# A change to a kernel

A Trainium2 kernel in raw Bass. Each change is traced through the code before it is run; then its result is given, and at the end why.

## The inputs

From the reference program:

~~~python
D_MODEL = 1024
BATCH = 1
SEQ = 256
DEPTH = 2
A_HEAD_DIM = 64
A_Q_HEADS = 8
A_KV_HEADS = 2
WINDOW = 128
ROPE_THETA = 10000.0
B_HEADS = 4
B_HEAD_DIM = 128
B_CONV = 4
B_CHUNK = 64
LRU_WIDTH = D_MODEL
LRU_BLOCKS = 4
LRU_CONV = 4
LRU_C = 8.0
D_FF = 4 * D_MODEL
A_Q_W = A_Q_HEADS * A_HEAD_DIM
A_KV_W = A_KV_HEADS * A_HEAD_DIM
B_W = B_HEADS * B_HEAD_DIM
HYB_SPLITS = (A_Q_W, A_KV_W, A_KV_W, 3 * B_W, B_W, B_HEADS, B_HEADS)
HYB_PROJ = A_Q_W + 2 * A_KV_W + 4 * B_W + 2 * B_HEADS
MIX_W = A_Q_W + B_W
N_HYB = (DEPTH + 1) // 2
N_REC = DEPTH // 2
DN_ALPHA = (2 * DEPTH) ** 0.25
DN_BETA = (8 * DEPTH) ** -0.25
LN_EPS = 1e-5
NORM_EPS = 1e-6
GRID_W = 64
CTX_LEN = 256
D_FF_2 = 4 * D_MODEL
N_MOD = 6
MLA_HEADS = 8
QK_NOPE = 64
QK_ROPE = 32
QK_DIM = QK_NOPE + QK_ROPE
V_DIM = 64
MLA_WIDTH = MLA_HEADS * V_DIM
Q_LORA = 256
KV_LORA = 128
AXIS_DIM = QK_ROPE // 2
Q_BLOCK = 128
SM_SCALE = 1.0 / math.sqrt(QK_DIM)
CONF_WIDTH = 256
CONF_K = 31
SC_WIDTH = 256
SC_K = 3
def setup_inputs(seed=0):
    out = dict(first_inputs(seed))
    for name, value in second_inputs(seed + 1).items():
        if name != "x":
            out[name + "_2"] = value
    return out
def setup_inputs(seed=0):
    import zlib
    import numpy as np
    out = dict(_drawn_inputs(seed))
    spreads = {}
    factors = {'hyb_sinks': 8.0,
     'hyb_a_log': 3.805,
     'hyb_norm_w': 8.0,
     'rec_conv_b': 3.165,
     'rec_b_a': 8.0,
     'rec_b_x': 8.0,
     'g_post_mix_2': 2.843,
     'g_post_mlp_2': 2.924,
     'g_q_2': 8.0,
     'g_kv_2': 3.548,
     'conf_dw_b_2': 7.486,
     'conf_ln_g_2': 4.164,
     'conf_ln_b_2': 8.0,
     'g_branch_2': 2.721}
    for name, (base, spread) in spreads.items():
        noise = np.random.default_rng([zlib.crc32(name.encode()), seed]).standard_normal(out[name].shape)
        drawn = base * np.exp(spread * noise) if base else spread * noise
        out[name] = __import__('jax').numpy.asarray(drawn.astype(out[name].dtype))
    for name, factor in factors.items():
        out[name] = (out[name] * factor).astype(out[name].dtype)
    return out
~~~

## The kernel

This version passes the check below. Parts that the changes do not touch are left out, as marked.

~~~python
import math
import numpy as np
import concourse.bass as bass
from concourse import mybir
F32 = mybir.dt.float32
F32R = mybir.dt.float32r
ALU = mybir.AluOpType
ACT = mybir.ActivationFunctionType
AX = mybir.AxisListType
P = 128
D = 1024
KT = D // P
SEQ = 256
CTX = 256
TB = SEQ + CTX
D_FF = 4096
DEPTH = 2
QUARTERS = D_FF // D
# ... lines 19 to 21 left out
A_DH = 64
A_HEADS = 8
B_HEADS = 4
# ... lines 25 to 28 left out
QK = 96
NOPE = 64
DV = 64
SM_SCALE = 1.0 / math.sqrt(QK)
# ... lines 33 to 35 left out
RAW_SLOTS = 8
SPLIT_SLOTS = 4
LEAD = SPLIT_SLOTS - 1
FIRST = 2
BANKS = 4
HYB_IN = 22
GATES = 4
# ... lines 43 to 57 stand in the diff
        _starts.append(len(UNIT_AT))
        for _ in range(_item):
            STREAM.append(("unit", len(UNIT_AT)))
            UNIT_AT.append(len(STREAM) - 1)
    else:
        MOD_RANGE[_item[0]] = range(len(MOD_AT), len(MOD_AT) + _item[1])
        for _ in range(_item[1]):
# ... lines 65 to 73 stand in the diff
    ("ln1_g", 2 * KT), ("ln1_b", 2 * KT), ("ln2_g", 2 * KT), ("ln2_b", 2 * KT),
    ("cond", 2 * KT), ("b_mod", DEPTH * N_MOD * KT),
    ("g_pre_mix", 2 * KT), ("g_post_mix", 2 * KT), ("g_pre_mlp", 2 * KT), ("g_post_mlp", 2 * KT),
    ("g_q", 4), ("g_kv", 2), ("conf_w", DEPTH * 2 * CONF_K), ("conf_b", 4), ("conf_g", 4), ("conf_beta", 4),
    ("sc_w", DEPTH * 2 * SC_K), ("g_branch", 2 * KT), ("tail", KT * 8),
]
PCOL, _at = {}, 0
for _name, _width in _PARAM_WIDTHS:
# ... lines 82 to 88 stand in the diff
    for name, width in widths:
        out[name] = at
        at += width
    return out, at
SCOL, N_SHARED = _columns(_SHARED)
HCOL, N_HYB = _columns(_HYB)
def program(nc, xT_in, ctxT_in, weights, params_in, shared_in, hyb_in, out):
    psum = nc.alloc_psum_tensor("psum", [P, 8, 512], F32)
    MODBANK = 7
    raw_ring = nc.alloc_sbuf_tensor("raw_ring", [P, RAW_SLOTS, D], F32)
    hi_ring = nc.alloc_sbuf_tensor("hi_ring", [P, SPLIT_SLOTS, D], F32R)
    lo_ring = nc.alloc_sbuf_tensor("lo_ring", [P, SPLIT_SLOTS, D], F32R)
    x = nc.alloc_sbuf_tensor("x", [P, KT, TB], F32)
    X_AT = (nc.sbuf_base + 31) // 32 * 32
    x_hi = nc.alloc_sbuf_tensor("x_hi", [P, KT, TB], F32R)
    x_lo = nc.alloc_sbuf_tensor("x_lo", [P, KT, TB], F32R)
    par = nc.alloc_sbuf_tensor("par", [P, N_PARAMS], F32)
    shared = nc.alloc_sbuf_tensor("shared", [P, N_SHARED], F32)
    ones = nc.alloc_sbuf_tensor("ones", [P, P], F32)
    eps = nc.alloc_sbuf_tensor("eps", [P, 2], F32)
    stat = nc.alloc_sbuf_tensor("stat", [P, TB], F32)
# ... lines 110 to 116 stand in the diff
    nc.alloc_sbuf_tensor("lam_place", [P, 6, KT], F32)
    SOFT_AT = (nc.sbuf_base + 31) // 32 * 32
    nc.alloc_sbuf_tensor("soft_place", [P, 4, 32], F32)
# ... lines 120 to 122 left out
    END = nc.sbuf_usable_end
# ... lines 124 to 167 left out
    h_o = h_gb[:, :, :].rearrange("p a b -> p (a b)").rearrange("p (h t) -> p h t", h=B_HEADS)
# ... lines 169 to 183 left out
    def pcol(name, i=0, n=1):
        return par[:, PCOL[name] + i:PCOL[name] + i + n]
    def hc(name, n=P, i=0):
        return h_const[:, HCOL[name] + i:HCOL[name] + i + n]
    def sc(name, n=P):
        return shared[:, SCOL[name]:SCOL[name] + n]
    ident = sc("ident")
    def bc(ap, n):
        return ap.unsqueeze(1).broadcast_to([P, n, ap.shape[1]])
    def bank(b, n=512):
        return psum[:, b, 0:n]
# ... lines 195 to 199 left out
    hi_ready, lo_ready, unit_done, mod_done = sem("hi_ready"), sem("lo_ready"), sem("unit_done"), sem("mod_done")
    drained = [sem(f"drained{b}") for b in range(BANKS)]
    x_loaded, shared_loaded, par_loaded, hyb_loaded, ctx_loaded = sem("x_loaded"), sem("shared_loaded"), sem("par_loaded"), sem("hyb_loaded"), sem("ctx_loaded")
    consts_set, split_hi, x_ready = sem("consts_set"), sem("split_hi"), sem("x_ready")
    pe_step, act_step, dve_step = sem("pe_step"), sem("act_step"), sem("dve_step")
    flags = {}
    def flag(name):
        if name not in flags:
            flags[name] = sem(name)
        return flags[name]
    class Link:
        def __init__(self, engine, step):
            self.engine, self.step, self.count = engine, step, 0
        def __call__(self, instruction):
            instruction.then_inc(self.step, 1)
            self.count += 1
            self.engine.wait_ge(self.step, self.count)
    now = {"exp": False}
    def exp_set():
        if not now["exp"]:
            nc.scalar.preload_act_table_set("natural_log_exp_and_others")
            now["exp"] = True
# ... lines 222 to 227 stand in the diff
                                hi_ring[:, u % SPLIT_SLOTS, :].bitcast(F32), ALU.subtract).then_inc(lo_ready, 1)
    def next_lo(dve, u):
        if u + LEAD < UNITS and u + LEAD not in AFTER_MODS:
            lo_split(dve, u + LEAD)
    def first_los(dve, u):
        for v in range(u, u + LEAD):
            lo_split(dve, v)
    def unit(pe, u, hi, lo, T, first=None, n=None, turn=None):
        n = u if n is None else n
        turn = u // BANKS if turn is None else turn
        pe.wait_ge(lo_ready, n + 1)
        if u >= BANKS:
            pe.wait_ge(drained[u % BANKS], turn)
        s = u % SPLIT_SLOTS
        for k in range(KT):
            if first:
                first(k)
            w_hi, w_lo = hi_ring[:, s, k * P:(k + 1) * P], lo_ring[:, s, k * P:(k + 1) * P]
            nc.tensor.matmul(bank(u % BANKS, T), w_hi, hi[:, k, 0:T], start=(k == 0), stop=False)
# ... lines 247 to 318 stand in the diff
        return h_small[:, i, a:b]
    def row2(i):
        return h_small[:, i, :].rearrange("p (t h) -> p t h", t=2)
# ... lines 322 to 327 left out
    def hyb_pe(pe):
# ... lines 329 to 335 left out
        for u in range(HYB_IN):
            unit(pe, u, x_hi, x_lo, SEQ, first=(lambda k: pe.wait_ge(x_ready, k + 1)) if u == 0 else None)
            if u == 5:
                pe.wait_ge(hyb_loaded, 16)
                pe.wait_ge(flag("g_ready"), 1)
                nc.tensor.matmul(psum[:, 4, 16:24], hc("tri"), row(G_STEP), start=True, stop=True).then_inc(flag("cumsum"), 1)
# ... lines 342 to 396 left out
        for level in range(1, len(DN_BLOCKS)):
# ... lines 398 to 448 left out
        last.then_inc(flag("o_sums"), 1)
        mods(pe, "o_sums")
        for f in range(2):
# ... lines 452 to 470 left out
            for t in range(4):
                h = f * 4 + t
                b = (h % 2) * A_DH
                o = psum[b:b + A_DH, 5 + h // 4, :].rearrange("p (n w) -> p n w", n=2)[:, (h // 2) % 2, :]
                v = [h_v[:, j, a:a + A_DH] for j in range(2)]
                nc.tensor.matmul(o[:, 0:P], v[0], h_pT[:, t, 0:P], start=True, stop=True)
# ... lines 477 to 490 stand in the diff
        exp_set()
        nc.scalar.activation(row(EXP_A, 0, 4), pcol("a_log", 0, 4), ACT.Exp).then_inc(flag("exp_abs"), 1)
        def silu(i):
            act.wait_ge(flag("conv_done"), i + 1)
            other_set()
            nc.scalar.activation(h_conv[:, i, :], h_conv[:, i, :], ACT.Silu).then_inc(flag("conv_silu"), 1)
# ... lines 497 to 501 left out
        def conv_rstd(n):
# ... lines 503 to 509 left out
            nc.scalar.activation(h_rs[:, :, :], h_rs[:, :, :], ACT.Exp, scale=-0.5).then_inc(flag("banks56_read"), 1)
        pending = []
        for u in range(HYB_IN):
            wait_unit(act, u)
            if u < HYB_TILES:
                nc.scalar.activation(h_pad[:, u, B_TAPS - 1:], bank(u % BANKS, SEQ), ACT.Copy).then_inc(drained[u % BANKS], 1)
                if 1 <= u <= 4:
                    silu(u - 1)
            elif u < 17:
                nc.scalar.activation(h_qk[:, u - 12, :], bank(u % BANKS, SEQ), ACT.Copy).then_inc(drained[u % BANKS], 1)
# ... lines 520 to 554 left out
        nc.scalar.activation(h_AT[:, :, :], cells(5, PAIRS, P), ACT.Copy).then_inc(flag("AT_ready"), 1)
        act.wait_ge(flag("qkT_ps"), 1)
        nc.scalar.activation(h_qkT[:, :, :], cells(3, PAIRS, P), ACT.Copy).then_inc(flag("qkT_ready"), 1)
        for level in range(1, len(DN_BLOCKS)):
            for dst, b, done, ready in ((h_Q, 0, "MT_ps", "MT_ready"), (h_TT, 5, "TT_ps", "TT_ready")):
                for part, half in enumerate(HALVES):
                    act.wait_ge(flag(done), 2 * level + part - 1)
                    nc.scalar.activation(dst[:, half[0]:half[-1] + 1, :], cells(b + part, PAIRS // 2, P), ACT.Copy).then_inc(flag(ready), 1)
        act.wait_ge(flag("u_ps"), 1)
        nc.scalar.activation(h_u[:, :, :], cells(0, PAIRS, P), ACT.Copy).then_inc(flag("u_ready"), 1)
        act.wait_ge(flag("S_ps"), 1)
        nc.scalar.activation(h_S[:, :, :], cells(3, 4, P), ACT.Copy).then_inc(flag("S_ready"), 1)
        act.wait_ge(flag("o_ps"), 1)
        nc.scalar.activation(h_sq[:, :, :], cells(5, 4, SEQ), ACT.Square).then_inc(flag("o_squares"), 1)
        act.wait_ge(flag("o_sums"), 1)
# ... lines 570 to 572 left out
        nc.scalar.activation(h_rs[:, :, :], h_rs[:, :, :], ACT.Exp, scale=-0.5).then_inc(flag("o_rstd"), 1)
        for f in range(2):
            act.wait_ge(flag("a_max"), f + 1)
            for i in range(8):
# ... lines 577 to 579 left out
                nc.scalar.activation(part, part, ACT.Exp, bias=h_soft[:, 1, i:i + 1],
                                     accum_out=h_soft[:, 2, i:i + 1]).then_inc(flag("a_exp"), 1)
            exp_set()
            nc.scalar.activation(h_soft[:, 3, :], h_soft[:, 3, :], ACT.Exp).then_inc(flag("a_exp"), 1)
# ... lines 584 to 591 stand in the diff
        link(nc.vector.memset(ones[:, :], 1.0))
        link(nc.vector.memset(eps[:, 0:1], LN_EPS))
        link(nc.vector.memset(cond[:, :, :], 0.0))
        nc.vector.memset(eps[:, 1:2], EPS).then_inc(consts_set, 1)
# ... lines 596 to 598 left out
        for k in range(KT):
            dve.wait_ge(split_hi, k + 1)
            nc.vector.tensor_tensor(x_lo[:, k, 0:SEQ], x[:, k, 0:SEQ], x_hi[:, k, 0:SEQ].bitcast(F32), ALU.subtract).then_inc(x_ready, 1)
# ... lines 602 to 695 left out
        for part in range(2):
            lower(1, part)
        for level in range(1, len(DN_BLOCKS)):
# ... lines 699 to 703 left out
            for part, half in enumerate(HALVES):
                dve.wait_ge(flag("TMT_ps"), 2 * level + part - 1)
                c = slice(half[0], half[-1] + 1)
                nc.vector.tensor_tensor(h_T[:, c, :], h_T[:, c, :], cells(2 + part, PAIRS // 2, P), ALU.subtract).then_inc(flag("T_ready"), 1)
# ... lines 708 to 714 left out
        nc.vector.tensor_tensor(h_vn[:, :, :], h_u[:, B_HEADS:, :], cells(4, 4, P), ALU.subtract).then_inc(flag("vn_ready"), 1)
# ... lines 716 to 718 left out
        nc.vector.tensor_tensor(h_o, cells(5, 4, SEQ), h_rs[:, :, :], ALU.mult).then_inc(flag("o_read"), 1)
        dve.wait_ge(flag("o_read"), 1)
        wait_drained(dve, HYB_IN - 1)
        nc.vector.scalar_tensor_tensor(h_o, h_o, pcol("norm_w"), h_z[:, :, :], ALU.mult, ALU.mult).then_inc(flag("o_gated"), 1)
        next_mods(dve, "o_sums")
        for f in range(2):
# ... lines 725 to 730 left out
            link(nc.vector.tensor_reduce(h_soft[:, 0, 4:8], h_p[:, :, P:3 * P], AX.X, ALU.max))
            two = lambda i: h_soft[:, i, :].rearrange("p (b t) -> p b t", b=2)
# ... lines 733 to 738 stand in the diff
            link(nc.vector.reciprocal(h_soft[:, 0, :], h_soft[:, 4, :]))
            for b, part in enumerate((h_p[:, :, 0:P], h_p[:, :, P:3 * P])):
                by = h_soft[:, 0, 4 * b:4 * b + 4].unsqueeze(2).broadcast_to([P, 4, part.shape[2]])
# ... lines 742 to 754 stand in the diff
            k = u - U_HOUT
            wait_unit(dve, u)
# ... lines 757 to 768 left out
    def norm_pe(pe, n, T, mean=None):
# ... lines 770 to 781 left out
    def norm_rstd_act(act, link, n, T, e):
# ... lines 783 to 786 left out
        nc.scalar.activation(rstd[:, 0:T], stat[:, 0:T], ACT.Exp, scale=-0.5).then_inc(flag("norm_rstd"), 1)
    def squares_act(act, n, T, src, name, at, place=None):
        for k in range(KT):
            act.wait_ge(flag(name), at + k + 1)
            nc.scalar.activation(sq[:, k, 0:T], src[:, k, 0:T], ACT.Square).then_inc(flag("norm_sq"), 1)
        if place:
            next_mods_act(act, place)
    def split_act(act, s, T, src, place=None):
# ... lines 795 to 802 stand in the diff
    def layer_norm_dve(dve, link, n, ln, g, b, s, ahead):
        T = SEQ
# ... lines 805 to 807 left out
        if ahead is not None:
            first_los(dve, ahead)
        dve.wait_ge(flag("norm_rstd"), n + 1)
        for k in range(KT):
# ... lines 812 to 816 left out
            else:
                last.then_inc(flag("normed_f32"), 1)
# ... lines 819 to 824 left out
    def modulated_dve(dve, link, n, T, l, part, s):
        dve.wait_ge(flag("norm_rstd"), n + 1)
        for k in range(KT):
# ... lines 828 to 831 left out
            last.then_inc(flag("normed_f32"), 1)
# ... lines 833 to 843 left out
    def mlp_pe(pe, m, base, T, s):
        with pe.Fori(0, QUARTERS) as i:
            turn = lambda u: i * 4 + u // BANKS
# ... lines 847 to 849 left out
            for j in range(KT):
                u = base + KT + j
                unit(pe, u, hid_hi, hid_lo, T,
                     first=(lambda k: pe.wait_ge(flag("hidden_ready"), i * KT + (KT * QUARTERS * m + k + 1))) if j == 0 else None,
                     n=i * 16 + u, turn=turn(u))
    def mlp_act(act, m, base, T):
        with act.Fori(0, QUARTERS) as i:
            for j in range(KT):
                u = base + j
                turn = i * 4 + u // BANKS
# ... lines 860 to 865 left out
    def mlp_dve(dve, m, base, T):
        for i in range(QUARTERS):
            first = base + 2 * KT * i
# ... lines 869 to 893 left out
    def rec_pe(pe, s):
# ... lines 895 to 897 left out
        for b in range(GATES):
# ... lines 899 to 904 left out
            for g, dst in enumerate((bank(u % BANKS), bank(4 + b % 2))):
                for m in range(2):
                    o = dst[:, m * SEQ:(m + 1) * SEQ]
                    for k in range(2):
                        c = (g * 4 + m * 2 + k) * P
                        w_hi, w_lo = hi_ring[:, u % SPLIT_SLOTS, c:c + P], lo_ring[:, u % SPLIT_SLOTS, c:c + P]
# ... lines 911 to 968 left out
    def rec_dve(dve, link, s):
# ... lines 970 to 979 left out
        def lo(k):
# ... lines 981 to 1017 left out
            nc.vector.tensor_tensor(r_q[:, k, :], r_q[:, k, :], r_gate[:, k, :], ALU.mult).then_inc(flag("normed_f32"), 1)
# ... lines 1019 to 1039 left out
    c_att_sq = Region(c_Q_at, END)("c_att_sq", [P, 4, TB])
# ... lines 1041 to 1045 left out
    c_o = r("c_o", [P, 4, TB])
# ... lines 1047 to 1078 left out
    def l2_pe(pe, L):
        l, T, S = L.l, L.T, L.S
# ... lines 1081 to 1089 left out
                nc.tensor.matmul(psum[0:QK, 6, 0:SEQ], sc("rot2")[0:QK, 0:QK], c_kr[0:QK, 0:SEQ], start=True,
                                 stop=True).then_inc(flag("kr_rot"), 1)
# ... lines 1092 to 1098 left out
        def place(j):
# ... lines 1100 to 1106 left out
        for h in range(HEADS):
            o = place(job + h)[0:NOPE, 0:TB]
            w_hi, w_lo = (ring[:, s, h * NOPE:(h + 1) * NOPE] for ring in (hi_ring, lo_ring))
# ... lines 1110 to 1112 left out
        for t in range(4):
            o = place(job + HEADS + t)
            c = slice(t * P, (t + 1) * P)
            w_hi, w_lo = (ring[:, s, 512:1024] for ring in (hi_ring, lo_ring))
# ... lines 1117 to 1119 left out
        for half in range(2):
# ... lines 1121 to 1124 left out
            for h in range(4):
                o = place(job + HEADS + 4 + 4 * half + h)[0:QK, 0:T]
                for k in range(2):
                    c = (2 * h + k) * QK
                    w_hi, w_lo = hi_ring[:, s, c:c + QK], lo_ring[:, s, c:c + QK]
# ... lines 1130 to 1137 left out
                last = nc.tensor.matmul(psum[0:QK, 4 + 2 * g + h // 2, (h % 2) * SEQ:(h % 2 + 1) * SEQ], sc("rot2")[0:QK, 0:QK],
                                        c_Q[0:QK, 4 * g + h, 0:SEQ], start=True, stop=True)
# ... lines 1140 to 1144 left out
        def scores(i):
            st, h = L.heads[i]
            first, n = keys(st)
# ... lines 1148 to 1164 left out
        def out_of(i):
            st, h = L.heads[i]
            first, n = keys(st)
# ... lines 1168 to 1178 left out
        def branch_pe(step):
# ... lines 1180 to 1192 left out
            if step == "rstd":
                pe.wait_ge(flag("branch_sq"), 3 * l + 2)
                pe.wait_ge(flag("branch_rstd"), 2 * l + 1)
# ... lines 1196 to 1200 left out
        for i in range(len(L.heads)):
# ... lines 1202 to 1204 left out
            if i + 2 < len(L.heads):
                scores(i + 2)
            if i:
                out_of(i - 1)
# ... lines 1209 to 1220 stand in the diff
        l, T, S = L.l, L.T, L.S
        for j, name in enumerate(ORDER):
            u = L.base + j
            i = int(name[1]) if name[1] in "01" else 0
            if j in (KV_SUM + 1, Q_SUM + 1):
# ... lines 1226 to 1233 left out
                nc.scalar.activation(rstd[:, 0:W], stat[:, 0:W], ACT.Exp, scale=-0.5).then_inc(flag("kvq_rstd"), 1)
# ... lines 1235 to 1246 left out
        wait_unit(act, L.base + L2_IN - 1)
        act.wait_ge(flag("kvq_normed"), 3 * l + 1)
        nc.scalar.activation(c_kh[:, :], c_kv[:, :], ACT.Copy).then_inc(flag("kvq_hi"), 1)
# ... lines 1250 to 1269 left out
        def exp(i):
# ... lines 1271 to 1274 left out
            for b in range(2):
                c = slice(2 * i + b, 2 * i + b + 1)
                exp_set()
                nc.scalar.activation(c_p[:, i % 2, b, 0:n * P], psum[:, 2 * (i % 2) + b, 0:n * P], ACT.Exp, bias=c_soft[:, 1, c],
                                     scale=SM_SCALE, accum_out=c_soft[:, 2, c]).then_inc(flag("p_exp"), 1)
        def branch_act(step):
# ... lines 1281 to 1287 left out
            if step in ("rstd", "last"):
# ... lines 1289 to 1292 left out
                nc.scalar.activation(rstd[:, 0:T], stat[:, 0:T], ACT.Exp, scale=-0.5).then_inc(flag("branch_rstd"), 1)
            if step == "rstd":
# ... lines 1295 to 1298 left out
                nc.scalar.activation(c_rstd[:, 0:T], c_stat[:, 0:T], ACT.Exp, scale=-0.5).then_inc(flag("sc_rstd"), 1)
            if step == "silu":
                for i in range(2):
                    act.wait_ge(flag("conf_scaled"), 2 * l + i + 1)
                    other_set()
                    link(nc.scalar.activation(c_conf[:, i, 0:T], c_conf[:, i, 0:T], ACT.Silu, scale=pcol("conf_g", 2 * l + i),
                                              bias=pcol("conf_beta", 2 * l + i)))
# ... lines 1306 to 1309 left out
        for i in range(len(L.heads)):
# ... lines 1311 to 1313 left out
            act.wait_ge(flag("pT_ps"), L.at + i + 1)
            if i >= 2:
                act.wait_ge(flag("o_head"), L.at + i - 1)
            nc.scalar.activation(c_pT[:, i % 2, 0:n * SEQ], cells(4, 8, P)[:, 0:2 * n, :].rearrange("p a b -> p (a b)"),
                                 ACT.Copy).then_inc(flag("pT_ready"), 1)
            if i + 2 < len(L.heads):
                exp(i + 2)
# ... lines 1321 to 1336 stand in the diff
            wait_unit(act, u)
            nc.scalar.activation(y[:, k, 0:T], bank(u % BANKS, T), ACT.Copy).then_inc(flag("y_ready"), 1)
# ... lines 1339 to 1342 left out
    def merged(k, T):
        return c_o[:, k, 0:T] if k < 4 else (c_conf[:, k - 4, 0:T] if k < 6 else c_sc[:, k - 6, 0:T])
    tap_done = []
    def l2_dve(dve, link, L):
        l, T, S = L.l, L.T, L.S
# ... lines 1348 to 1353 left out
        def split(ap):
            return ap.rearrange("p (s t) -> p s t", s=S)
        R = slice(NOPE, QK)
        cos2, sin2 = sc("cos2", SEQ)[R, :], sc("sin2", SEQ)[R, :]
# ... lines 1358 to 1445 left out
                nc.vector.tensor_copy(c_o[:, h // 2, st * SEQ:(st + 1) * SEQ], bank(6, SEQ)).then_inc(flag("o_heads_read"), 1)
        def branch_dve(step):
# ... lines 1448 to 1457 left out
            if step == "silu":
# ... lines 1459 to 1462 left out
                for i in range(2):
                    nc.vector.scalar_tensor_tensor(c_sc[:, i, 0:T], c_sc[:, i, 0:T], pcol("g_branch", KT * l + 6 + i), c_rstd[:, 0:T],
                                                   ALU.mult, ALU.mult).then_inc(flag("branch_normed"), 1)
            if step == "last":
                dve.wait_ge(flag("branch_rstd"), 2 * l + 2)
                for i in range(2):
                    nc.vector.scalar_tensor_tensor(c_conf[:, i, 0:T], c_conf[:, i, 0:T], pcol("g_branch", KT * l + 4 + i), rstd[:, 0:T],
                                                   ALU.mult, ALU.mult).then_inc(flag("branch_normed"), 1)
# ... lines 1471 to 1485 left out
        for i in range(len(L.heads)):
            if i in L.hooks:
                branch_dve(L.hooks[i])
            if i + 1 < len(L.heads):
                normalised(i + 1)
            if i + 2 < len(L.heads):
                top(i + 2)
            pair_out(i - 1)
            do_taps(L.taps)
# ... lines 1495 to 1512 stand in the diff
            next_lo(dve, u)
    def coef_dve(dve, link, l):
        n = N_MOD * KT
        c = coef[:, l].rearrange("p m k s -> p (m k) s")
        sums = mod_sums[:, 2 * n * l:2 * n * (l + 1)].rearrange("p (m s) -> p m s", s=2)
        link(nc.vector.tensor_tensor(c, sums, pcol("b_mod", n * l, n).unsqueeze(2).broadcast_to([P, n, 2]), ALU.add))
        for part, g in ((1, "g_pre_mix"), (4, "g_pre_mlp")):
            gain = pcol(g, KT * l, KT).unsqueeze(2).broadcast_to([P, KT, 2])
            link(nc.vector.scalar_tensor_tensor(coef[:, l, part], coef[:, l, part], 1.0, gain, ALU.add, ALU.mult))
        for part, g in ((2, "g_post_mix"), (5, "g_post_mlp")):
            gain = pcol(g, KT * l, KT).unsqueeze(2).broadcast_to([P, KT, 2])
            link(nc.vector.tensor_tensor(coef[:, l, part], coef[:, l, part], gain, ALU.mult))
    LAYERS = [Layer(l) for l in range(DEPTH)]
    with nc.Block() as block:
        @block.sync
        def _(sp):
            def first_turn(a, b):
                for s in range(a, b):
                    sp.dma_start(raw_ring[:, s, :], weights[s]).then_inc(raw_loaded[s], 16)
# ... lines 1532 to 1553 left out
        def _(pool):
            for u in range(UNITS):
                slot, turn = UNIT_AT[u] % RAW_SLOTS, UNIT_AT[u] // RAW_SLOTS
                pool.wait_ge(raw_loaded[slot], 16 * turn + 16)
                if u >= SPLIT_SLOTS:
                    pool.wait_ge(unit_done, u - SPLIT_SLOTS + 1)
                nc.gpsimd.tensor_scalar(hi_ring[:, u % SPLIT_SLOTS, :], raw_ring[:, slot, :], 1.0, 0.0, ALU.mult, ALU.add).then_inc(hi_ready, 1)
        @block.scalar
        def _(act):
# ... lines 1563 to 1580 left out
            for L in LAYERS:
                squares_act(act, L.norm, TB, x, "x_updated", L.updated - KT)
                norm_rstd_act(act, link, L.norm, TB, 1)
                split_act(act, L.split, TB, y, None if L.l else "pre_mix")
                l2_act(act, link, L)
# ... lines 1586 to 1592 stand in the diff
                    wait_drained(act, base + MLP_UNITS - KT + k)
                    nc.scalar.activation(sq[:, k, 0:L.T], y[:, k, 0:L.T], ACT.Square).then_inc(flag("norm_sq"), 1)
                norm_rstd_act(act, link, L.norm + 3, L.T, 1)
        @block.vector
        def _(dve):
# ... lines 1598 to 1606 left out
            mlp_dve(dve, 1, U_MLP2, SEQ)
            layer_norm_dve(dve, link, 3, 3, "ln2_g", "ln2_b", None, None)
            for L in LAYERS:
                if L.l == 0:
                    first_los(dve, U_L2)
                modulated_dve(dve, link, L.norm, TB, L.l, 0, L.split)
# ... lines 1613 to 1625 stand in the diff
                gated_dve(dve, link, L.norm + 3, L.T, L.l, 5)
        @block.tensor
        def _(pe):
            hyb_pe(pe)
            norm_pe(pe, 0, SEQ, (0, U_HOUT))
            mlp_pe(pe, 0, U_MLP1, SEQ, 0)
            norm_pe(pe, 1, SEQ, (1, U_MLP1 + MLP_UNITS - KT))
            rec_pe(pe, 1)
            norm_pe(pe, 2, SEQ, (2, U_ROUT))
            mlp_pe(pe, 1, U_MLP2, SEQ, 3)
            norm_pe(pe, 3, SEQ, (3, U_MLP2 + MLP_UNITS - KT))
            for L in LAYERS:
# ... lines 1638 to 1648 stand in the diff
    return np.asarray(v).reshape(-1, P).T
def _unit(w, rows, cols):
    part = w[rows, :][:, cols]
    return part.reshape(-1, P, part.shape[1]).transpose(1, 0, 2).reshape(P, -1)
def _column_units(w, start, count, rows=slice(0, D)):
# ... lines 1654 to 1662 left out
def _weight_stream(i):
# ... lines 1664 to 1667 left out
    for t in range(4):
        heads = np.concatenate([w[:, t * A_DH:(t + 1) * A_DH], w[:, (t + 4) * A_DH:(t + 5) * A_DH]], axis=1)
# ... lines 1670 to 1680 left out
    for l in range(DEPTH):
        w = i["w_in_2"][l]
        conf, sc = 416, 928
# ... lines 1684 to 1694 left out
        for half in range(2):
# ... lines 1696 to 1709 left out
    both = lambda name: np.concatenate([_tiles(i[name][l]) for l in range(DEPTH)], axis=1)
# ... lines 1711 to 1717 left out
        "cond": np.stack([_tiles(i["c_2"][0]), _tiles(i["c_ctx_2"])], axis=2).reshape(P, -1),
# ... lines 1719 to 1728 left out
    return np.ascontiguousarray(np.concatenate([p[name] for name, _ in _PARAM_WIDTHS], axis=1))
def _constants():
    f = np.float32
    a = np.arange(P)
    half = A_DH // 2
# ... lines 1734 to 1736 left out
    for to in range(P):
# ... lines 1738 to 1753 left out
    cos2, sin2, rot2 = np.ones((P, SEQ), f), np.zeros((P, SEQ), f), np.zeros((P, P), f)
    for d in range(QK - NOPE):
        pos = (t // 64 if d < axis else t % 64).astype(f)
        angle = (pos * inv[d % (axis // 2)]).astype(f)
        cos2[NOPE + d], sin2[NOPE + d] = np.cos(angle), np.sin(angle)
        if d % axis < axis // 2:
# ... lines 1760 to 1766 stand in the diff
def _features_first(a):
    return np.ascontiguousarray(a.T.reshape(KT, P, -1).transpose(1, 0, 2))
def layout(inputs):
    i = {name: np.asarray(v) for name, v in inputs.items()}
# ... lines 1771 to 1783 left out
~~~

## The check

Each version is built for the chip and then run in the instruction-level simulator with its race detector on. The run must end, and the outputs must be finite and agree with the reference within bounds. A version can fail by a data race, a semaphore race, a deadlock, NaN or inf, wrong values, a read of memory that it has not written, or a refusal by the build. The simulator fills memory that was never written with NaN and refuses most reads of bytes that still belong to an earlier tile.

## Change 1, to the kernel above

~~~diff
--- before.py
+++ after.py
@@ -43,15 +43,14 @@
 L2_IN = 14
 MLP_UNITS = 2 * KT * QUARTERS
 MOD_UNITS = DEPTH * N_MOD * KT
-_CHAIN = [("v_tok", 2), ("gram", 2), ("qk", 1), ("AT", 2)]
-_CHAIN += [(f"{part}{level}", 1 if part == "MT" else 2) for level in range(1, 7) for part in ("MT", "TMT")]
-_CHAIN += [("wT", 2), ("S", 1), ("wS", 2), ("o", 3), ("o_sums", 4), ("scores0", 3), ("probs0", 1), ("scores1", 3), ("probs1", 1),
-           ("merge", 3)]
+_CHAIN = [("v_tok", 2), ("gram", 2), ("qk", 0), ("AT", 6)]
+_CHAIN += [(f"{part}{level}", 1) for level in range(1, 7) for part in ("MT", "TMT")]
+_CHAIN += [("wT", 1), ("S", 1), ("wS", 1), ("o", 1), ("o_sums", 6), ("scores0", 7), ("probs0", 1), ("scores1", 7), ("probs1", 1)]
 _NORM = lambda n: [(f"mean{n}", 2), (f"norm{n}", 4)]
-_STREAM = [HYB_IN] + _CHAIN + [KT] + _NORM(0) + [MLP_UNITS] + _NORM(1) + [KT, GATES, ("gates", 4), KT, ("scan", 8), KT] + _NORM(2)
+_STREAM = [HYB_IN] + _CHAIN + [KT] + _NORM(0) + [MLP_UNITS] + _NORM(1) + [KT, GATES, ("gates", 6), KT, ("scan", 10), KT] + _NORM(2)
 _STREAM += [MLP_UNITS] + _NORM(3)
 L2_UNITS = L2_IN + 3 + KT + MLP_UNITS
-_STREAM += [("pre_mix", 6), L2_IN + 3 + KT, ("pre_mlp", 6), MLP_UNITS, L2_UNITS]
+_STREAM += [("pre_mix", 8), L2_IN + 3 + KT, MLP_UNITS, L2_UNITS]
 UNIT_AT, MOD_AT, STREAM, MOD_RANGE, _starts = [], [], [], {}, []
 for _item in _STREAM:
     if isinstance(_item, int):
@@ -65,9 +64,14 @@
             STREAM.append(("mod", len(MOD_AT)))
             MOD_AT.append(len(STREAM) - 1)
 U_HYB, U_HOUT, U_MLP1, U_REC, U_GATES, U_RGELU, U_ROUT, U_MLP2, U_L2, U_MLP3 = _starts[:10]
-AFTER_MODS = {u + i for u in (U_HOUT, U_MLP1, U_REC, U_ROUT, U_MLP2, U_L2, U_MLP3) for i in range(LEAD)}
+AFTER_MODS = {u + i for u in (U_HOUT, U_MLP1, U_REC, U_ROUT, U_MLP2, U_L2) for i in range(LEAD)}
 UNITS = len(UNIT_AT)
 assert len(MOD_AT) == MOD_UNITS
+BATCHES = [14, 10, 12, 12]
+BATCH_AT = [sum(BATCHES[:b]) for b in range(len(BATCHES) + 1)]
+WIDE = max(BATCHES)
+COND_AT = 2 * (WIDE - 1)
+assert 2 * BATCH_AT[-1] == MOD_UNITS
 _PARAM_WIDTHS = [
     ("hyb_conv", 12 * B_TAPS), ("norm_w", 1), ("sinks", A_HEADS), ("a_log", B_HEADS), ("dt_bias", B_HEADS),
     ("rec_conv", KT * B_TAPS), ("rec_conv_b", KT), ("b_a", KT), ("b_x", KT), ("lam", KT),
@@ -82,7 +86,7 @@
     PCOL[_name] = _at
     _at += _width
 N_PARAMS = _at
-_SHARED = [("ident", P), ("rot2", P), ("cos2", SEQ), ("sin2", SEQ), ("fold", 2)]
+_SHARED = [("ident", P), ("rot2", P), ("cos2", SEQ), ("sin2", SEQ), ("fold", 2 * WIDE)]
 _HYB = [("rot1", P), ("tri", P), ("incl", P), ("low1", P), ("up", 7 * P), ("cos1", SEQ), ("sin1", SEQ), ("window", 2 * P)]
 def _columns(widths):
     at, out = 0, {}
@@ -110,7 +114,7 @@
     rstd = nc.alloc_sbuf_tensor("rstd", [P, TB], F32)
     normed = nc.alloc_sbuf_tensor("normed", [P, 2, TB], F32)
     coef = nc.alloc_sbuf_tensor("coef", [P, DEPTH, N_MOD, KT, 2], F32)
-    cond = nc.alloc_sbuf_tensor("cond", [P, KT, 32], F32)
+    cond = nc.alloc_sbuf_tensor("cond", [P, KT, COND_AT + 32], F32)
     mod_rows = nc.alloc_sbuf_tensor("mod_rows", [P, 2 * P], F32)
     mod_sums = nc.alloc_sbuf_tensor("mod_sums", [P, 2 * MOD_UNITS], F32)
     LAM_AT = (nc.sbuf_base + 31) // 32 * 32
@@ -222,6 +226,7 @@
     def other_set():
         now["exp"] = False
     HYB_TILES = 12
+    LATE_FIRST = [4, 5, 6, 7, 0, 1, 2, 3]
     def lo_split(dve, u):
         dve.wait_ge(hi_ready, u + 1)
         nc.vector.tensor_tensor(lo_ring[:, u % SPLIT_SLOTS, :], raw_ring[:, UNIT_AT[u] % RAW_SLOTS, :],
@@ -247,72 +252,73 @@
             nc.tensor.matmul(bank(u % BANKS, T), w_hi, lo[:, k, 0:T], start=False, stop=False)
             last = nc.tensor.matmul(bank(u % BANKS, T), w_lo, hi[:, k, 0:T], start=False, stop=(k == KT - 1))
         last.then_inc(unit_done, 1)
-    def first_units(pe, u, hi, lo, T, first, n=None, turn=lambda u: u // BANKS):
+    def first_units(pe, u, hi, lo, T, first, n=None, turn=lambda u: u // BANKS, order=range(KT)):
         n = u if n is None else n
         pe.wait_ge(lo_ready, n + FIRST)
         for v in range(u, u + FIRST):
             pe.wait_ge(drained[v % BANKS], turn(v))
-        for k in range(KT):
+        for k in order:
             first(k)
             for v in range(u, u + FIRST):
                 s = v % SPLIT_SLOTS
                 w_hi, w_lo = hi_ring[:, s, k * P:(k + 1) * P], lo_ring[:, s, k * P:(k + 1) * P]
-                nc.tensor.matmul(bank(v % BANKS, T), w_hi, hi[:, k, 0:T], start=(k == 0), stop=False)
+                nc.tensor.matmul(bank(v % BANKS, T), w_hi, hi[:, k, 0:T], start=(k == order[0]), stop=False)
                 nc.tensor.matmul(bank(v % BANKS, T), w_hi, lo[:, k, 0:T], start=False, stop=False)
-                last = nc.tensor.matmul(bank(v % BANKS, T), w_lo, hi[:, k, 0:T], start=False, stop=(k == KT - 1))
-                if k == KT - 1:
+                last = nc.tensor.matmul(bank(v % BANKS, T), w_lo, hi[:, k, 0:T], start=False, stop=(k == order[-1]))
+                if k == order[-1]:
                     last.then_inc(unit_done, 1)
     def wait_unit(engine, u, n=None):
         engine.wait_ge(unit_done, (u if n is None else n) + 1)
     def wait_drained(engine, u, turn=None):
         engine.wait_ge(drained[u % BANKS], (u // BANKS if turn is None else turn) + 1)
     ROWS_AT, SUMS_AT = 0, 2 * P
-    SUMS_PLACES = ["merge", "pre_mix", "pre_mlp"]
-    SUMS_TAKEN = [0] + [MOD_RANGE[place][-1] // 2 + 1 for place in SUMS_PLACES]
-    def turn_group(pe, g):
-        pe.wait_ge(flag("rows_read"), g + 1)
+    SUMS_TAKEN = [0, 2, 4]
+    def turned_at(b, j):
+        c = SUMS_AT + 4 * BATCH_AT[b] + 2 * BATCHES[b] * j
+        return slice(c, c + 2 * BATCHES[b])
+    def turn_batch(pe, b):
+        pe.wait_ge(flag("rows_read"), b + 1)
         for j in range(2):
-            c = SUMS_AT + 4 * g + 2 * j
-            last = nc.tensor.matmul(psum[:, MODBANK, c:c + 2], mod_rows[:, j * P:(j + 1) * P], sc("fold", 2), start=True, stop=True)
-        last.then_inc(flag("group_turned"), 1)
+            last = nc.tensor.matmul(psum[:, MODBANK, turned_at(b, j)], mod_rows[:, j * P:(j + 1) * P], sc("fold", 2 * BATCHES[b]),
+                                    start=True, stop=True)
+        last.then_inc(flag("batch_turned"), 1)
     def mods(pe, place):
         for m in MOD_RANGE[place]:
             g, half = divmod(m, 2)
+            b = max(b for b in range(len(BATCHES)) if BATCH_AT[b] <= g)
+            i = g - BATCH_AT[b]
             slot, turn = MOD_AT[m] % RAW_SLOTS, MOD_AT[m] // RAW_SLOTS
             pe.wait_ge(raw_loaded[slot], 16 * turn + 16)
-            if half == 0 and g:
-                pe.wait_ge(flag("rows_read"), g)
-            if half == 0 and g in SUMS_TAKEN[1:]:
-                pe.wait_ge(flag("sums_taken"), SUMS_TAKEN.index(g))
+            if half == 0 and i == 0 and b in SUMS_TAKEN[1:]:
+                pe.wait_ge(flag("sums_taken"), SUMS_TAKEN.index(b))
+            elif half == 0 and i == 0 and b:
+                turn_batch(pe, b - 1)
             for k in range(4):
                 q = 4 * half + k
-                last = nc.tensor.matmul(psum[32 * k:32 * k + 32, MODBANK, ROWS_AT:ROWS_AT + 2 * P], cond[:, q, :],
-                                        raw_ring[:, slot, 2 * k * P:2 * (k + 1) * P], start=(half == 0), stop=(half == 1))
+                last = nc.tensor.matmul(psum[32 * k:32 * k + 32, MODBANK, ROWS_AT:ROWS_AT + 2 * P],
+                                        cond[:, q, COND_AT - 2 * i:COND_AT - 2 * i + 32], raw_ring[:, slot, 2 * k * P:2 * (k + 1) * P],
+                                        start=(half == 0 and i == 0), stop=(half == 1 and i == BATCHES[b] - 1))
             last.then_inc(mod_done, 1)
-            if half and g not in SUMS_TAKEN:
-                turn_group(pe, g - 1)
-        if place in SUMS_PLACES:
-            turn_group(pe, MOD_RANGE[place][-1] // 2)
+    def batch_ends(place):
+        return [b for b in range(len(BATCHES)) if 2 * BATCH_AT[b + 1] - 1 in MOD_RANGE[place]]
     def next_mods(dve, place):
-        for m in MOD_RANGE[place]:
-            g, half = divmod(m, 2)
-            if half:
-                rows_wait(dve, g)
-                nc.vector.tensor_copy(mod_rows[:, :], psum[:, MODBANK, ROWS_AT:ROWS_AT + 2 * P]).then_inc(flag("rows_read"), 1)
-    def next_mods_act(act, place, part=None):
-        for m in (MOD_RANGE[place] if part is None else MOD_RANGE[place][part]):
-            g, half = divmod(m, 2)
-            if half:
-                rows_wait(act, g)
-                nc.scalar.activation(mod_rows[:, :], psum[:, MODBANK, ROWS_AT:ROWS_AT + 2 * P], ACT.Copy).then_inc(flag("rows_read"), 1)
-    def rows_wait(engine, g):
-        engine.wait_ge(mod_done, 2 * g + 2)
-        if g:
-            engine.wait_ge(flag("group_turned"), g)
+        for b in batch_ends(place):
+            dve.wait_ge(mod_done, 2 * BATCH_AT[b + 1])
+            if b:
+                dve.wait_ge(flag("batch_turned"), b)
+            nc.vector.tensor_copy(mod_rows[:, :], psum[:, MODBANK, ROWS_AT:ROWS_AT + 2 * P]).then_inc(flag("rows_read"), 1)
+    def next_mods_act(act, place):
+        for b in batch_ends(place):
+            act.wait_ge(mod_done, 2 * BATCH_AT[b + 1])
+            act.wait_ge(flag("batch_turned"), b)
+            nc.scalar.activation(mod_rows[:, :], psum[:, MODBANK, ROWS_AT:ROWS_AT + 2 * P], ACT.Copy).then_inc(flag("rows_read"), 1)
     def take_sums(dve, n):
-        a, b = SUMS_TAKEN[n], SUMS_TAKEN[n + 1]
-        dve.wait_ge(flag("group_turned"), b)
-        nc.vector.tensor_copy(mod_sums[:, 4 * a:4 * b], psum[:, MODBANK, SUMS_AT + 4 * a:SUMS_AT + 4 * b]).then_inc(flag("sums_taken"), 1)
+        dve.wait_ge(flag("batch_turned"), SUMS_TAKEN[n + 1])
+        for b in range(SUMS_TAKEN[n], SUMS_TAKEN[n + 1]):
+            to = mod_sums[:, 4 * BATCH_AT[b]:4 * BATCH_AT[b + 1]].rearrange("p (g j s) -> p j g s", j=2, s=2)
+            for j in range(2):
+                last = nc.vector.tensor_copy(to[:, j], psum[:, MODBANK, turned_at(b, j)].rearrange("p (g s) -> p g s", s=2))
+        last.then_inc(flag("sums_taken"), 1)
         dve.wait_ge(flag("sums_taken"), n + 1)
     BETA, ABS, EXP_ABS, NEG, S1, S2, POLY, RELU_A, G_STEP, EXP_A, G, EXP_G, TAIL, BETA_G, TMP, A_IN = range(16)
     def row(i, a=0, b=PAIRS):
@@ -477,14 +483,15 @@
                 nc.tensor.matmul(o[:, P:SEQ], v[0], h_pT[:, t, P:2 * P], start=True, stop=False)
                 last = nc.tensor.matmul(o[:, P:SEQ], v[1], h_pT[:, t, 2 * P:3 * P], start=False, stop=True)
             last.then_inc(flag("a_out_ps"), 1)
-        mods(pe, "merge")
-        for u in range(U_HOUT, U_HOUT + KT):
-            unit(pe, u, x_hi, x_lo, SEQ, first=(lambda k: pe.wait_ge(flag("merged"), 2)) if u == U_HOUT else None)
+        first_units(pe, U_HOUT, x_hi, x_lo, SEQ, lambda k: pe.wait_ge(flag("merged"), 1 if k >= 4 else 2), order=LATE_FIRST)
+        turn_batch(pe, 1)
+        for u in range(U_HOUT + FIRST, U_HOUT + KT):
+            unit(pe, u, x_hi, x_lo, SEQ)
     def hyb_act(act, link):
         act.wait_ge(consts_set, 1)
         act.wait_ge(par_loaded, 16)
         other_set()
-        nc.scalar.activation(cond[:, :, 0:2], pcol("cond", 0, 2 * KT).rearrange("p (k s) -> p k s", s=2), ACT.Silu).then_inc(flag("cond_set"), 1)
+        nc.scalar.activation(cond[:, :, COND_AT:COND_AT + 2], pcol("cond", 0, 2 * KT).rearrange("p (k s) -> p k s", s=2), ACT.Silu).then_inc(flag("cond_set"), 1)
         act.wait_ge(x_loaded, 16)
         for k in range(KT):
             nc.scalar.activation(x_hi[:, k, 0:SEQ], x[:, k, 0:SEQ], ACT.Copy).then_inc(split_hi, 1)
@@ -584,8 +591,9 @@
             act.wait_ge(flag("a_pT_ps"), f + 1)
             nc.scalar.activation(h_pT[:, :, :].rearrange("p t c -> p (t c)").rearrange("p (j c) -> p j c", c=P), cells(2, 12, P),
                                  ACT.Copy).then_inc(flag("a_pT_ready"), 1)
-        act.wait_ge(flag("o_gated"), 1)
-        nc.scalar.activation(x_hi[:, 4:8, 0:SEQ], h_o, ACT.Copy).then_inc(flag("merged_hi"), 1)
+            if f == 0:
+                act.wait_ge(flag("o_gated"), 1)
+                nc.scalar.activation(x_hi[:, 4:8, 0:SEQ], h_o, ACT.Copy).then_inc(flag("merged_hi"), 1)
         act.wait_ge(flag("a_out_ps"), 2)
         nc.scalar.activation(x_hi[:, 0:4, 0:SEQ], cells(5, 4, SEQ), ACT.Copy).then_inc(flag("merged_hi"), 1)
     def hyb_dve(dve, link):
@@ -733,6 +741,9 @@
             link(nc.vector.tensor_tensor(two(0), two(0), bc(sinks, 2), ALU.max))
             nc.vector.tensor_tensor(two(3), bc(sinks, 2), two(0), ALU.subtract)
             nc.vector.tensor_scalar(h_soft[:, 1, :], h_soft[:, 0, :], -1.0, None, ALU.mult).then_inc(flag("a_max"), 1)
+            if f:
+                dve.wait_ge(flag("merged_hi"), 1)
+                nc.vector.tensor_tensor(x_lo[:, 4:8, 0:SEQ], h_o, x_hi[:, 4:8, 0:SEQ].bitcast(F32), ALU.subtract).then_inc(flag("merged"), 1)
             next_mods(dve, f"scores{f}")
             dve.wait_ge(flag("a_exp"), 9 * (f + 1))
             link(nc.vector.tensor_tensor(h_soft[:, 4, :], h_soft[:, 2, :], h_soft[:, 3, :], ALU.add))
@@ -742,13 +753,10 @@
                 last = nc.vector.tensor_tensor(part, part, by, ALU.mult)
             last.then_inc(flag("a_probs"), 1)
             next_mods(dve, f"probs{f}")
-        dve.wait_ge(flag("merged_hi"), 1)
-        nc.vector.tensor_tensor(x_lo[:, 4:8, 0:SEQ], h_o, x_hi[:, 4:8, 0:SEQ].bitcast(F32), ALU.subtract).then_inc(flag("merged"), 1)
+        first_los(dve, U_HOUT)
         dve.wait_ge(flag("merged_hi"), 2)
         nc.vector.tensor_tensor(x_lo[:, 0:4, 0:SEQ], cells(5, 4, SEQ), x_hi[:, 0:4, 0:SEQ].bitcast(F32),
                                 ALU.subtract).then_inc(flag("merged"), 1)
-        next_mods(dve, "merge")
-        first_los(dve, U_HOUT)
         take_sums(dve, 0)
         coef_dve(dve, link, 0)
         for u in range(U_HOUT, U_HOUT + KT):
@@ -795,8 +803,8 @@
         for k in range(KT):
             act.wait_ge(flag("normed_f32"), KT * s + k + 1)
             nc.scalar.activation(x_hi[:, k, 0:T], src[:, k, 0:T], ACT.Copy).then_inc(split_hi, 1)
-            if place and 2 * k + 2 <= len(MOD_RANGE[place]):
-                next_mods_act(act, place, slice(2 * k, 2 * k + 2))
+        if place:
+            next_mods_act(act, place)
     def split_dve(dve, s, k, T, src):
         dve.wait_ge(split_hi, KT * (s + 1) + k + 1)
         nc.vector.tensor_tensor(x_lo[:, k, 0:T], src[:, k, 0:T], x_hi[:, k, 0:T].bitcast(F32), ALU.subtract).then_inc(x_ready, 1)
@@ -1209,12 +1217,13 @@
         out_of(len(L.heads) - 1)
         if len(L.heads) in L.hooks:
             branch_pe(L.hooks[len(L.heads)])
+        pe.wait_ge(flag("branch_rstd"), 2 * l + 2)
         for i in range(4):
             pe.wait_ge(flag("attn_sq"), 4 * l + i + 1)
-            last = nc.tensor.matmul(bank(6, T), ones[:, :], c_att_sq[:, i, 0:T], start=(i == 0), stop=(i == 3))
+            last = nc.tensor.matmul(bank(7, T), ones[:, :], c_att_sq[:, i, 0:T], start=(i == 0), stop=(i == 3))
         last.then_inc(flag("attn_sum"), 1)
         out = L.base + L2_IN + 3
-        first_units(pe, out, x_hi, x_lo, T, lambda k: pe.wait_ge(x_ready, KT * (L.split + 2) + k + 1))
+        first_units(pe, out, x_hi, x_lo, T, lambda k: pe.wait_ge(x_ready, KT * (L.split + 2) + LATE_FIRST.index(k) + 1), order=LATE_FIRST)
         for u in range(out + FIRST, out + KT):
             unit(pe, u, x_hi, x_lo, T)
     def l2_act(act, link, L):
@@ -1321,16 +1330,20 @@
         if len(L.heads) in L.hooks:
             branch_act(L.hooks[len(L.heads)])
         for i in range(4):
-            act.wait_ge(flag("o_heads_read"), (L.at + len(L.heads)) // 2)
+            act.wait_ge(flag("o_heads_read"), (L.at + len(L.heads)) // 2 - 3 + i)
             nc.scalar.activation(c_att_sq[:, i, 0:T], c_o[:, i, 0:T], ACT.Square).then_inc(flag("attn_sq"), 1)
+        act.wait_ge(flag("branch_normed"), 4 * (l + 1))
+        for k in LATE_FIRST[0:2]:
+            nc.scalar.activation(x_hi[:, k, 0:T], merged(k, T), ACT.Copy).then_inc(split_hi, 1)
         act.wait_ge(flag("attn_sum"), l + 1)
-        act.wait_ge(flag("branch_normed"), 4 * (l + 1))
         exp_set()
-        link(nc.scalar.activation(stat[:, 0:T], bank(6, T), ACT.Ln, bias=eps[:, 1:2], scale=1.0 / (4 * P)))
+        link(nc.scalar.activation(stat[:, 0:T], bank(7, T), ACT.Ln, bias=eps[:, 1:2], scale=1.0 / (4 * P)))
         exp_set()
         nc.scalar.activation(rstd[:, 0:T], stat[:, 0:T], ACT.Exp, scale=-0.5).then_inc(flag("attn_rstd"), 1)
-        for k in range(KT):
-            act.wait_ge(flag("normed_f32"), KT * (L.split + 1) + k + 1)
+        for k in LATE_FIRST[2:4]:
+            nc.scalar.activation(x_hi[:, k, 0:T], merged(k, T), ACT.Copy).then_inc(split_hi, 1)
+        for i, k in enumerate(LATE_FIRST[4:]):
+            act.wait_ge(flag("normed_f32"), KT * (L.split + 1) + i + 1)
             nc.scalar.activation(x_hi[:, k, 0:T], merged(k, T), ACT.Copy).then_inc(split_hi, 1)
         for k in range(KT):
             u = L.base + L2_IN + 3 + k
@@ -1495,18 +1508,22 @@
         pair_out(len(L.heads) - 1)
         if len(L.heads) in L.hooks:
             branch_dve(L.hooks[len(L.heads)])
+        dve.wait_ge(flag("branch_normed"), 4 * (l + 1))
+        for i, k in enumerate(LATE_FIRST[:4]):
+            dve.wait_ge(split_hi, KT * (L.split + 2) + i + 1)
+            nc.vector.tensor_tensor(x_lo[:, k, 0:T], merged(k, T), x_hi[:, k, 0:T].bitcast(F32), ALU.subtract).then_inc(x_ready, 1)
         dve.wait_ge(flag("attn_rstd"), l + 1)
+        def attn_lo(k):
+            dve.wait_ge(split_hi, KT * (L.split + 2) + 4 + k + 1)
+            nc.vector.tensor_tensor(x_lo[:, k, 0:T], c_o[:, k, 0:T], x_hi[:, k, 0:T].bitcast(F32), ALU.subtract).then_inc(x_ready, 1)
         for k in range(4):
             nc.vector.scalar_tensor_tensor(c_o[:, k, 0:T], c_o[:, k, 0:T], pcol("g_branch", KT * l + k), rstd[:, 0:T], ALU.mult,
                                            ALU.mult).then_inc(flag("normed_f32"), 1)
-        for k in range(4):
-            split_dve(dve, L.split + 1, k, T, c_o)
-        dve.wait_ge(flag("branch_normed"), 4 * (l + 1))
+            if k:
+                attn_lo(k - 1)
+        attn_lo(3)
         for k in range(4, KT):
             dve.sem_inc(flag("normed_f32"), 1)
-        for k in range(4, KT):
-            dve.wait_ge(split_hi, KT * (L.split + 2) + k + 1)
-            nc.vector.tensor_tensor(x_lo[:, k, 0:T], merged(k, T), x_hi[:, k, 0:T].bitcast(F32), ALU.subtract).then_inc(x_ready, 1)
         for k in range(KT):
             u = L.base + L2_IN + 3 + k
             wait_unit(dve, u)
@@ -1586,7 +1603,7 @@
                 norm_rstd_act(act, link, L.norm + 1, L.T, 1)
                 squares_act(act, L.norm + 2, L.T, x, "x_updated", L.updated)
                 norm_rstd_act(act, link, L.norm + 2, L.T, 1)
-                split_act(act, L.split + 2, L.T, y, None if L.l else "pre_mlp")
+                split_act(act, L.split + 2, L.T, y)
                 base = L.base + L2_IN + 3 + KT
                 mlp_act(act, 2 + L.l, base, L.T)
                 for k in range(KT):
@@ -1613,13 +1630,10 @@
                 if L.l == 0:
                     take_sums(dve, 1)
                 l2_dve(dve, link, L)
+                if L.l == 0:
+                    coef_dve(dve, link, 1)
                 gated_dve(dve, link, L.norm + 1, L.T, L.l, 2)
-                if L.l == 0:
-                    first_los(dve, U_MLP3)
                 modulated_dve(dve, link, L.norm + 2, L.T, L.l, 3, L.split + 2)
-                if L.l == 0:
-                    take_sums(dve, 2)
-                    coef_dve(dve, link, 1)
                 dve.wait_ge(x_ready, KT * (L.split + 4))
                 link(nc.vector.memset(y[:, :, 0:L.T], 0.0))
                 mlp_dve(dve, 2 + L.l, L.base + L2_IN + 3 + KT, L.T)
@@ -1638,11 +1652,10 @@
                 norm_pe(pe, L.norm, TB)
                 if L.l == 0:
                     mods(pe, "pre_mix")
+                    turn_batch(pe, 3)
                 l2_pe(pe, L)
                 norm_pe(pe, L.norm + 1, L.T)
                 norm_pe(pe, L.norm + 2, L.T)
-                if L.l == 0:
-                    mods(pe, "pre_mlp")
                 mlp_pe(pe, 2 + L.l, L.base + L2_IN + 3 + KT, L.T, L.split + 2)
                 norm_pe(pe, L.norm + 3, L.T)
 def _tiles(v):
@@ -1760,7 +1773,7 @@
             rot2[NOPE + d + axis // 2, NOPE + d] = -1
         else:
             rot2[NOPE + d - axis // 2, NOPE + d] = 1
-    fold = (a[:, None] % 32 == np.arange(2)[None, :]).astype(f)
+    fold = (a[:, None] % 32 == np.arange(2 * WIDE)[None, :]).astype(f)
     shared = {"ident": np.eye(P, dtype=f), "rot2": rot2, "cos2": cos2, "sin2": sin2, "fold": fold}
     pack = lambda d, widths: np.ascontiguousarray(np.concatenate([d[n] for n, _ in widths], axis=1).astype(f))
     return pack(shared, _SHARED), pack(hyb, _HYB)
~~~

### Trace

1. Hunks in order.
- The mod stream is redistributed; `merge` and `pre_mlp` go, and `U_MLP3` leaves `AFTER_MODS`. `BATCHES`, `WIDE` and `COND_AT` are new.
- `fold` grows to 28 columns and `cond` to 58.
- `first_units` takes an `order`. Bank 7 rows now accumulate over a batch, with `turn_batch`, `batch_ends` and a new `take_sums`.
- Hybrid tail: x_hi/x_lo tiles 4 to 7 are written earlier, and the output units start on them.
- L2 tail: the attention sum moves from bank 6 to bank 7, squares start per tile, and split order becomes 4,5,6,7,0,1,2,3.
- `coef_dve(1)` moves after `l2_dve`, and PE calls `turn_batch(3)` after pre_mix.

2. Stream total. v_tok to AT give 10, the levels 12, wT to o 4, o_sums 6, and scores/probs 7+1+7+1 = 16: together 48. Four norms give 24 (72), gates 6 (78), scan 10 (88), pre_mix 8 (96). `MOD_UNITS` = 2·6·8 = 96. Batch starts are 0, 14, 24, 36, 48 groups. Final mods are 27 (o_sums), 47 (probs1), 71 (scan) and 95 (pre_mix).

3. Rows. Does the shifted window place each group correctly? COND_AT = 26. At i=0 the window is 26:58 with data at rows 0,1; at i=5 it is 16:48 with data at rows 10,11; at i=13 it is 0:32 with data at rows 26,27. All else is zero from `memset(cond[:, :, :], 0.0)`, which precedes `consts_set`, and ACT waits for that. `fold` column c picks partitions with a%32 == c, so column 2i+s sums the four quadrants. Every offset is a multiple of 8 bytes, and N and M are legal.

4. Accumulation across 28 mods in bank 7. Could another start=True clear the bits midway? The Trainium skill's PSUM page says `first_mm` clears the whole bank over the written quadrants. Starts on rows occur only at i=0, half=0, once per quadrant. `turn_batch(0)` runs at mod 28 before its matmuls, `turn_batch(1)` after mod 47, `turn_batch(2)` before mod 72's matmuls, and `turn_batch(3)` after mod 95. None falls inside a batch. Printed users of other banks through the recurrent layer are 0 to 6; `norm_pe`'s bank is left out.

5. Overwriting rows during a read. Batch 1 starts after `rows_read` ≥ 1 and batch 3 after ≥ 3. Batch 2 starts after `sums_taken` ≥ 1, which needs `batch_turned` ≥ 2, hence `rows_read` ≥ 2. `mod_rows` is rewritten only after `batch_turned` ≥ b. No engine pair meets in bank 7 here.

6. Sums. `turned_at` reaches 256+4·48 = 448, under 512. For batch 1, j=1: start 256+56+20 = 332, width 20. `take_sums` scatters to 4g+2j+s, the former layout. Layer 0 needs mod_sums 0:96, exactly batches 0 and 1; layer 1 takes 96:192. The final copy increments, and DVE waits for it before `coef_dve`. The copies write disjoint columns on one FIFO engine.

7. Hybrid deadlock. At mod 28 PE waits `rows_read` ≥ 1; DVE reaches `next_mods("o_sums")` after o_gated, which needs o_sums, signalled before `mods`. At mod_done ≥ 28 DVE copies. In f=1 DVE posts a_max, then waits `merged_hi` ≥ 1. ACT posts that after a_pT_ready of f=0 and `o_gated`, both behind DVE already. At probs1 DVE needs mod_done ≥ 48; PE needs nothing from DVE beyond a_probs 2. `first_los(22)` needs raw slots freed by mods 40 to 42, all in scores1.

8. Output units 22 and 23 use banks 2 and 3, last read by ACT's `cells(2, 12, P)` copy. PE waited on `a_pT_ready` in the lines before the output products, as those products read h_pT (the wait itself is left out). Tiles 4 to 7 need merged ≥ 1, the others ≥ 2. Start is at k=4, stop at k=3. ACT and DVE read banks 5 and 6 meanwhile, distinct banks. DVE then waits batch_turned 2; PE turns batch 1 after unit 23 without needing DVE's drains.

9. Does writing x_hi[4:8] after f=0, or x_lo[4:8] during f=1, hit a scratch tensor placed at `X_AT`? The placements are left out. h_pT and h_v were already live under the old x_hi[4:8] write; for h_p and the f=1 queries nothing printed decides. This stays a residual risk.

10. Ring waits later. Gates: with G0 at p, unit R2 is at p+12 and needs p+4, mod 60, which has no DVE wait. Scan: ROUT2 needs mod 70, before the rows_read wait at 72, so even an early `first_los` cannot lock. Pre_mix: U_L2+0..2 need mods 88 to 90, which follow `norm_pe`, fed by ACT. ACT then copies rows after its splits, PE turns batch 3, and DVE takes sums before `l2_dve`. No cycle.

11. U_MLP3 now directly follows the output units, so `next_lo` at out+5..out+7 splits its first three; the explicit `first_los` is gone, so each is split once.

12. L2 squares. `o_heads_read` thresholds are total−3+i. With 16 heads stream by stream there are 8 pairs: i=0 waits 5, the second stream's first pair; i=3 waits 8. With 8 heads, 9 to 12, this layer's pairs 1 to 4. c_att_sq lies over c_Q, but ACT has passed the last head's `pT_ps`, hence every score matmul is complete. Head order is left out; pairs rising by h satisfy it.

13. Bank 7 for the attention sum: PE waits `branch_rstd` ≥ 2l+2, so ACT has read the last branch sum; the layer-0 mod sums were taken before. DVE may still copy bank 6, now untouched. Is rstd overwritten while DVE scales conf? ACT's `wait_ge(flag("branch_normed"), 4 * (l + 1))` precedes the Exp.

14. Split counts. ACT increments split_hi for 4,5,6,7,0,1,2,3. DVE waits base+1..4 for tiles 4 to 7, then base+5..8 in `attn_lo`. Beyond branch_normed, tiles 6 and 7 depend on attn_sum only. For k=0 DVE scales, ACT copies at normed_f32 +1, and `attn_lo(0)` follows the k=1 scale. PE waits index+1, matching x_ready order. The four trailing `sem_inc`s come after ACT's last wait, proved by base+8. x_hi writes follow the last o_heads_read, so attention reads are over.

15. `coef_dve(1)` precedes its first use in layer 1, with sums already taken. SBUF grows 832+104 bytes; the total cannot be formed.

16. Every printed wait balances. The riskiest new access is the early x_hi[4:8]/x_lo[4:8] write in the hybrid; its operand order is closed by `act.wait_ge(flag("o_gated"), 1)` and DVE's merged_hi wait, while aliasing is undecided. The bank 7 accumulation is closed by the `turn_batch` placement. The forecast is a pass.

Verdict before the run: it passes the check (chance of passing: 83 in 100).

### Result

The version passed the check. It also gave the right result on a Trainium2 chip.

## Why change 1 passed

A near version failed with a data race:

~~~text
PsumBankConflict: PSUM bank conflict (core 0): PE WRITE(psum) and the earlier DVE READ(psum) both use PSUM bank 7, partitions 0-31, and nothing orders them: the earlier instruction is DVE instruction #218 and engine PE is only synchronized with DVE instructions through #216.
Prior Instruction I-4069 : DVE TensorCopy out=[dt.float32@mod_sums_set+2:[[192, 128], [4, 14], [1, 2]]] in=[dt.float32@psum_set+3868:[[4096, 128], [1, 28]]] 
[cut]
~~~

From that version to this one:

~~~diff
--- before.py
+++ after.py
@@ -314,6 +314,6 @@
             nc.scalar.activation(mod_rows[:, :], psum[:, MODBANK, ROWS_AT:ROWS_AT + 2 * P], ACT.Copy).then_inc(flag("rows_read"), 1)
     def take_sums(dve, n):
+        dve.wait_ge(flag("batch_turned"), SUMS_TAKEN[n + 1])
         for b in range(SUMS_TAKEN[n], SUMS_TAKEN[n + 1]):
-            dve.wait_ge(flag("batch_turned"), b + 1)
             to = mod_sums[:, 4 * BATCH_AT[b]:4 * BATCH_AT[b + 1]].rearrange("p (g j s) -> p j g s", j=2, s=2)
             for j in range(2):
~~~

Bank 7 is easiest to break where DVE takes the first sums. In `hyb_pe`, `turn_batch(pe, 1)` comes after the first two output units and waits only for `rows_read` ≥ 2. It does not wait for anything DVE does in `take_sums(dve, 0)`. The line that keeps the two apart is `dve.wait_ge(flag("batch_turned"), SUMS_TAKEN[n + 1])`: DVE reads nothing until both batches are turned. PE's next write to the bank, the start of batch 2, waits for `sums_taken` ≥ 1.

The near version waited for `batch_turned` ≥ `b + 1` inside the loop, so DVE could copy batch 0 after one turn, while PE was free to write batch 1's sums. The message's read starts at 3868 = 7·512 + 284, and 284 = 256 + 28 is `turned_at(0, 1)`, width 28: batch 0's second copy, DVE #218. PE was ordered only through #216, likely the second `merged` increment. The PE write is not named; likely it is `turn_batch(pe, 1)`. The columns differ, yet the PSUM page of the Trainium skill says that two engines collide per bank and 32-partition quadrant, whatever the address. That rule, which the message also applies, decides the case.

The trace in hindsight. The forecast was right. Steps 5 to 8 decided it: batch 2 starts only after `sums_taken` ≥ 1, and step 8 notes "DVE then waits batch_turned 2". They never asked outright whether the turn of batch 1 could meet DVE's copy of batch 0; step 5 closed with "No engine pair meets in bank 7 here", which is true, but its reasons do not cover that pair.



Step 9 left the placement of scratch at `X_AT` open, and steps 4, 8 and 12 touched left-out lines (the bank of `norm_pe`, the `a_pT_ready` wait, the head order). The passing check and the right result on the chip show no harm from them.

To carry over. When sums of several batches share one PSUM bank and one engine copies them out, check that the copy of the earliest batch starts only after the last write that PE may issue to that bank before its next wait on the copier; disjoint columns do not help.
